# A change to a kernel

A Trainium2 kernel in raw Bass. Each change is traced through the code before it is run; then its result is given, and at the end why.

## The inputs

From the reference program:

~~~python
D_MODEL = 1024
BATCH = 1
SEQ = 512
DEPTH = 1
CHUNK = 64
SB_BLOCK = 128
SB_HEADS = 8
SB_HEAD_DIM = 64
SB_WIDTH = SB_HEADS * SB_HEAD_DIM
RET_HEADS = 8
RET_QK_DIM = 64
RET_V_DIM = 128
RET_QK_WIDTH = RET_HEADS * RET_QK_DIM
RET_V_WIDTH = RET_HEADS * RET_V_DIM
IN_COLS = 3 * SB_WIDTH + 2 * RET_QK_WIDTH + 2 * RET_V_WIDTH
N_BRANCHES = 2
ROPE_BASE = 10000.0
N_GROUPS = 4
EXPERTS_PER_GROUP = 4
N_EXPERTS = N_GROUPS * EXPERTS_PER_GROUP
TOP_K_IN_GROUP = 2
D_FF_EXPERT = 512
EPS = 1e-6
HEAD_DIM = 64
MIX_WIDTH = D_MODEL
N_HEADS_A = (MIX_WIDTH // 2) // HEAD_DIM
N_HEADS_B = (MIX_WIDTH // 2) // HEAD_DIM
D_NOPE = HEAD_DIM
D_ROPE = HEAD_DIM // 2
KV_RANK = 2 * HEAD_DIM
V_DIM = HEAD_DIM
IDX_HEADS = 8
IDX_DIM = HEAD_DIM
TOPK_MAX = 256
Q_BLOCK = 128
DILATED_PATTERNS = ((128, 1), (512, 4), (2048, 16))
CROSS_HEADS = 4
CROSS_HEAD_DIM = D_MODEL // CROSS_HEADS
MEM_TOKENS = 256
D_FF = 4 * D_MODEL
ROPE_THETA = 10000.0
NORM_EPS = 1e-6
_drawn_inputs = setup_inputs
def setup_inputs(seed=0):
    out = dict(first_inputs(seed))
    for name, value in second_inputs(seed + 1).items():
        if name != "x":
            out[name + "_2"] = value
    return out
def setup_inputs(seed=0):
    import zlib
    import numpy as np
    out = dict(_drawn_inputs(seed))
    spreads = {}
    factors = {'b_gate': 3.686,
     'ret_norm_g': 3.066,
     'b_group_router': 3.861,
     'b_expert_router': 4.508,
     'norm_mix_g_2': 3.004,
     'kv_norm_g_2': 8.0,
     'norm_cross_g_2': 8.0,
     'norm_mem_g_2': 8.0,
     'norm_mlp_g_2': 9.664,
     'norm_final_g_2': 7.425}
    for name, (base, spread) in spreads.items():
        noise = np.random.default_rng([zlib.crc32(name.encode()), seed]).standard_normal(out[name].shape)
        drawn = base * np.exp(spread * noise) if base else spread * noise
        out[name] = __import__('jax').numpy.asarray(drawn.astype(out[name].dtype))
    for name, factor in factors.items():
        out[name] = (out[name] * factor).astype(out[name].dtype)
    return out
~~~

## The kernel

This version passes the check below. Parts that the changes do not touch are left out, as marked.

~~~python
import numpy as np
import concourse.bass as bass
from concourse import mybir
F32 = mybir.dt.float32
FR = mybir.dt.float32r
I32 = mybir.dt.int32
U32 = mybir.dt.uint32
ACT = mybir.ActivationFunctionType
ALU = mybir.AluOpType
AX = mybir.AxisListType
P = 128
D = 1024
S = 512
KT = D // P
TB = S // P
HEADS = 8
HD = 64
RV = 128
NG, NE = 4, 16
NR = NG + NE
FF = 512
MEM = 256
CH_HEADS, CH_DIM = 4, 256
TOPK = min(256, S // 4)
FREQ = HD // 2
FREQ_R = 16
EPS = 1e-6
BIG = 1e30
CHUNK_COLS = 2048
RING = 2
MOE_RING = 12
MOE_AHEAD = 6
MOE_HI = 4
PAIRS = NE // 2
SEG = {512: 0, 384: 512, 128: 896, 256: 1024}
SPAN = 1280
NR_WIDE = 32
COLS = {}
_at = 0
for _name, _n in [("mix", KT), ("bgate", 2 * KT), ("ret", KT), ("ffn", KT), ("end1", KT), ("mix2", KT), ("kv", 1),
                  ("cross", KT), ("mem", KT), ("mlp", KT), ("eps", 1)]:
    COLS[_name] = _at
    _at += _n
N_COLS = _at
LAYERS = [("sb_q", 2), ("sb_k", 2), ("sb_v", 2), ("ret_v", 4), ("ret_q", 2), ("ret_k", 2),
          ("gate_sb", 4), ("sb_out", 2), ("ret_g", 4), ("gate_ret", 4), ("ret_out", 4), ("out", 4),
          ("k_mem", 4),
          ("keys", 1), ("q_idx", 2), ("q_nope", 2), ("q_rope", 1),
          ("q_b", 2), ("k_b", 2), ("v_b", 2), ("out2", 4), ("q_cross", 4),
          ("o_cross", 4), ("up0", 4)]
TILES_OF = {"keys": 3, "sb_v": 8, "sb_out": 8, "ret_v": 16, "v_b": 8}
FIRST_CHUNK, FIRST_TILE = {}, {}
_c = _t = 0
for _name, _n in LAYERS:
    FIRST_CHUNK[_name], FIRST_TILE[_name] = _c, _t
    _c += _n
    _t += TILES_OF.get(_name, 2 * _n)
N_CHUNKS = _c
N_OF = dict(LAYERS)
def build(nc, d):
    BASE = 16512
    def at(name, kb, shape, dt=F32):
        return nc.alloc_sbuf_tensor_at(name, shape, dt, offset=BASE + int(kb * 1024))
    def sem(name):
        return nc.alloc_semaphore(name)
# ... lines 66 to 71 stand in the diff
    y_lo = at("y_lo", 96, [P, KT, S], FR)
    res = at("res", 112, [P, KT, S])
    ident = at("ident", 128, [P, P])
    neg_tri = at("neg_tri", 128.5, [P, P])
    neg_ones = at("neg_ones", 129, [P, P])
    ones = at("ones", 129.5, [P, P])
    before = at("before", 130, [P, P])
    cos64 = at("cos64", 130.5, [P, S])
    sin64 = at("sin64", 132.5, [P, S])
    cos32 = at("cos32", 134.5, [P, S])
    sin32 = at("sin32", 136.5, [P, S])
    cols = at("cols", 138.5, [P, N_COLS])
    def col(name, i=0):
        return cols[:, COLS[name] + i:COLS[name] + i + 1]
    psum = nc.alloc_psum_tensor("psum", [P, 8, 512], F32)
    flat = psum[:, :, :].rearrange("p b n -> p (b n)")
    raw_landed = [sem(f"raw_landed{b}") for b in range(RING)]
    hi_ready = sem("hi_ready")
    lo_ready = sem("lo_ready")
    tile_done = sem("tile_done")
    bank_free = sem("bank_free")
    consts_landed = sem("consts_landed")
    def load_chunk(sp, c, i=0):
        if isinstance(c, int) and c >= N_CHUNKS:
            return
        if c >= RING:
            sp.wait_ge(lo_ready, c - 1 + RING * i)
        sp.dma_start(raw[c % RING][:, :], d["w_dense"][c + RING * i]).then_inc(raw_landed[c % RING], 16)
    def split_hi(act, c, tiles_before, i=0, ti=0):
        if c >= N_CHUNKS:
            return
        if c >= RING:
            act.wait_ge(tile_done, tiles_before + ti)
        act.wait_ge(raw_landed[c % RING], 16 * (c // RING + 1) + 16 * i)
        act.activation(w_hi[c % RING][:, :], raw[c % RING][:, :], ACT.Copy).then_inc(hi_ready, 1)
    def split_lo(pool, c, i=0):
        if c >= N_CHUNKS:
            return
        pool.wait_ge(hi_ready, c + 1 + RING * i)
        pool.tensor_tensor(w_lo[c % RING][:, :], raw[c % RING][:, :], w_hi[c % RING][:, :].bitcast(F32),
                           ALU.subtract).then_inc(lo_ready, 1)
    def loop(eng, n, body):
        if n == 1:
            body(0)
        else:
            with eng.Fori(0, n) as i:
                body(i)
    def turns(name):
        n = N_OF[name]
        return (n // 2, 2) if n % 2 == 0 else (1, 1)
    def per_chunk(name):
        return TILES_OF.get(name, 2 * N_OF[name]) // N_OF[name]
    def dense_sync(sp, name, after=None):
        n, k = turns(name)
        c0 = FIRST_CHUNK[name]
        def body(i):
            for b in range(k):
                load_chunk(sp, c0 + 4 + b, i)
                if after:
                    after(b)
        loop(sp, n, body)
    def dense_pool(pool, name, after=None, halves_first=False, splits=2):
        n, k = turns(name)
        c0 = FIRST_CHUNK[name]
        def body(i):
            for b in range(k):
                if after and not halves_first:
                    after(pool, i, b)
                if b < splits:
                    split_lo(pool, c0 + 2 + b, i)
                if after and halves_first:
                    after(pool, i, b)
        loop(pool, n, body)
    def dense_act(act, name, evac=None, hooks=None, ahead=True, tile_hooks=None, splits=2):
        n, k = turns(name)
        c0, t0, per = FIRST_CHUNK[name], FIRST_TILE[name], per_chunk(name)
        if evac and t0:
            act.wait_ge(bank_free, t0 + 4)
        def body(i):
            for b in range(k):
# ... lines 152 to 176 left out
    def three_pass(pe, out, lh, ll, rh, rl, first, last, **more):
        pe.matmul(out, lh, rh, start=first, stop=False, **more)
        pe.matmul(out, lh, rl, start=False, stop=False, **more)
        return pe.matmul(out, ll, rh, start=False, stop=last, **more)
# ... lines 181 to 185 left out
    def dense_pe(pe, name, ah, al, n_tok=S, kts=KT, hooks=None,
# ... lines 187 to 189 left out
        def body(i):
            for b in range(k):
                slot = (c0 + b) % RING
                wh = w_hi[slot][:, :].rearrange("p (m k n) -> p m k n", k=kts, n=P)
                wl = w_lo[slot][:, :].rearrange("p (m k n) -> p m k n", k=kts, n=P)
# ... lines 195 to 200 left out
                for m, kt in steps:
                    j = per * b + m
                    bank = (t0 + j) % 4
# ... lines 204 to 209 left out
                    mm = three_pass(pe, psum[:, bank, 0:n_tok], wh[:, m, kt, :], wl[:, m, kt, :],
# ... lines 211 to 222 left out
    def dense_rows(pe, name, ah, al, hooks=None, norm=None):
        c0, t0 = FIRST_CHUNK[name], FIRST_TILE[name]
        for b in range(2):
            slot = (c0 + b) % RING
            wh, wl = (w[slot][:, :].rearrange("p (k n) -> p k n", n=S) for w in (w_hi, w_lo))
            pe.wait_ge(lo_ready, c0 + b + 1)
            for m in range(TB):
                bank = (t0 + m) % 4
                if b == 0:
                    pe.wait_ge(bank_free, t0 + m + 1)
                for k in range(4):
# ... lines 234 to 236 left out
                    mm = three_pass(pe, psum[:, bank, :], ah[:, kt, m * P:(m + 1) * P], al[:, kt, m * P:(m + 1) * P],
                                    wh[:, k, :], wl[:, k, :], kt == 0, kt == KT - 1)
# ... lines 239 to 245 left out
    class Norm:
        def __init__(self, tag, x, gain, temps_kb, n_tok=S, hi=None, lo=None, out=None, bank=0,
                     rstd_kb=None, y_kb=None, sums=True, deferred=False, more_sq=()):
            self.x, self.gain, self.n, self.hi, self.lo, self.out, self.bank = x, gain, n_tok, hi, lo, out, bank
# ... lines 250 to 291 left out
        def act_root(self, act):
            act.wait_ge(n_summed, self.u + 1)
            act.activation(self.rms[:, :], psum[:, self.bank, 0:self.n], ACT.Sqrt, scale=1.0 / D, bias=col("eps"))\
# ... lines 295 to 347 left out
        def pe(self, pe):
            pe.wait_ge(n_added, (KT - 1) * (self.u + 1))
            pe.matmul(psum[:, self.bank, 0:self.n], ones[:, :], self.sum[:, :], start=True, stop=True)\
# ... lines 351 to 395 left out
    norm1 = Norm("norm1", res, "mix", 152, hi=x_hi, lo=x_lo, bank=4, more_sq=(144, 146, 148, 150, 164, 166))
    u_hi = at("x_gained_hi", 168, [P, KT, S], FR)
    u_lo = at("x_gained_lo", 184, [P, KT, S], FR)
# ... lines 399 to 405 left out
    tri_r, minus_r, ident_r = (at(n, 140 + i / 2, [P, P], FR) for i, n in enumerate(("neg_tri_r", "neg_ones_r", "ident_r")))
    hide_r = at("hide_r", 141.5, [P, 2, P], FR)
# ... lines 408 to 435 left out
    def norm_qkv_vector(dve):
        dve.wait_ge(cols_landed, 16)
        def first_low(part, high, low):
            dve.wait_ge(high, 1)
            k4 = slice(4 * part, 4 * part + 4)
            dve.tensor_tensor(by_k(w_lo[0])[:, :, k4, :], by_k(raw[0])[:, :, k4, :],
                              by_k(w_hi[0])[:, :, k4, :].bitcast(F32), ALU.subtract).then_inc(low, 1)
# ... lines 443 to 456 left out
        for kt in range(4):
            x_low(kt)
        first_low(1, hi_ready, lo_ready)
        for kt in range(4, KT):
            x_low(kt)
        for kt in range(1, 5):
            norm1.add_square(dve, kt)
        split_lo(dve, 1)
        for kt in range(5, KT):
# ... lines 466 to 484 left out
    def norm_qkv_scalar(act):
        act.wait_ge(cols_landed, 16)
        act.sem_inc(bank_free, 4)
        norm1.warm_up(act)
        def first_high(part, done):
            k4 = slice(4 * part, 4 * part + 4)
            act.activation(by_k(w_hi[0])[:, :, k4, :], by_k(raw[0])[:, :, k4, :], ACT.Copy).then_inc(done, 1)
        def norm_high(kt):
            norm1.wait_scaled(act, kt + 1)
            act.activation(x_hi[:, kt, :], norm1.y[kt % 3][:, :], ACT.Copy).then_inc(n_high, 1)
        def x_high(kt):
            act.wait_ge(x_landed[kt // 2], 16)
            act.activation(u_hi[:, kt, :], res[:, kt, :], ACT.Copy, scale=col("mix", kt)).then_inc(u_high, 1)
        act.wait_ge(first_landed, 16)
        first_high(0, first_high_done)
        for kt in range(4):
            x_high(kt)
        act.wait_ge(raw_landed[0], 16)
        first_high(1, hi_ready)
        for kt in range(4, KT):
            x_high(kt)
        for kt in range(5):
            norm1.square(act, kt)
        split_hi(act, 1, 0)
        for kt in range(5, KT):
            norm1.square(act, kt)
        split_hi(act, 2, 2)
        norm1.act_root(act)
        for kt in range(3):
            norm_high(kt)
        split_hi(act, 3, 4)
        for kt in range(3, KT):
            norm_high(kt)
        dense_act(act, "sb_k")
        dense_act(act, "sb_v", lambda e, i, j, bank: j >= TB and e.activation(
            sb_v[:, j - TB, :], psum[:, bank, :], ACT.Copy).then_inc(bank_free, 2))
    def norm_qkv_tensor(pe):
        pe.wait_ge(fills, 2)
        for _ in range(18):
            pe.matmul(psum[:, 7, 0:P], ones[:, :], ones[:, :], start=True, stop=True)
        class FirstParts:
            def wait_split(self, pe, n):
                pe.wait_ge(u_low, n)
                if n == 1:
                    pe.wait_ge(first_low_done, 1)
                if n == 5:
                    pe.wait_ge(lo_ready, 1)
        dense_pe(pe, "sb_q", u_hi, u_lo, norm=FirstParts(), by_parts=True, tile_hooks={2: lambda: norm1.pe(pe)})
        dense_pe(pe, "sb_k", u_hi, u_lo)
        dense_rows(pe, "sb_v", x_hi, x_lo, norm=norm1)
    za = [at(f"sb_log{b}", 168 + 5 * b, [P, SPAN]) for b in range(2)]
    zw = [at(f"sb_weight{b}", 178 + 5 * b, [P, SPAN]) for b in range(2)]
    Z = [flat[:, 1536 * b:1536 * b + SPAN] for b in range(2)]
    l_hi = at("sb_log_hi", 88, [P, SPAN], FR)
    l_lo = at("sb_log_lo", 104, [P, SPAN], FR)
    ret_v = at("ret_v", 190, [P, TB, D])
    s_hi = at("sb_sums_hi", 206, [P, 3 * P], FR)
    s_sum, s_lo = at("sb_sums", 188, [P, 3 * P]), at("sb_sums_lo", 142.5, [P, 3 * P], FR)
    s_added, s_high, s_low = sem("sb_sums_added"), sem("sb_sums_high"), sem("sb_sums_low")
    z_done, z_abs, z_exp, z_ln, l_done, l_high, l_low, c_done, w_done, y_done, y_high, y_low = (
        sem("sb_" + n) for n in ("scores", "abs", "exp", "ln", "softplus", "logs_high", "logs_low", "logs",
                                 "weights", "values", "high", "low"))
    V_C, V_T = FIRST_CHUNK["ret_v"], FIRST_TILE["ret_v"]
    FIRST_V = 3
    TILES_V = {0: 2, 1: 2, 2: 2, 3: 2, 4: 1, 5: 2, 6: 1, 7: 1}
    UPTO_V = [FIRST_V + sum(TILES_V[g] for g in range(h + 1)) for h in range(HEADS)]
    def tiles_of(h):
        return range(UPTO_V[h] - TILES_V[h], UPTO_V[h])
    SECOND_V = [tiles_of(h)[1] for h in range(HEADS) if TILES_V[h] == 2]
    def span(j):
        n = S - P * j
        return SEG[n], n
    moved = [sem(f"rotated_moved{b}") for b in range(2)]
    OTHER_ROWS = 64
    sb_other = [at(f"sb_other{b}", kb, [P, 2, 3 * P]) for b, kb in enumerate((93, 109))]
    def other_rows(sp, g):
        for r in (0, HD):
            home, other = slice(r, r + HD), slice(HD - r, P - r)
            for i, t in enumerate((sb_k, sb_q)):
                sp.dma_start(sb_other[g % 2][other, i, :], t[home, g, P:S]).then_inc(moved[g % 2], 16)
# ... lines 565 to 572 stand in the diff
                pe.wait_ge(bank_free, V_T + j + 3)
# ... lines 574 to 581 stand in the diff
            if h >= 2:
                pe.wait_ge(w_done, h - 1)
            if h % 2 == 0:
                pe.wait_ge(moved[g % 2], OTHER_ROWS * (g // 2 + 1))
            for j in (1, 0, 2, 3):
                o, n = span(j)
                if j == 0:
                    r = HD * (h % 2)
                    keys, queries = sb_k[r:r + HD, g, 0:P], sb_q[r:r + HD, g, :]
                else:
                    r = HD * (1 - h % 2)
                    keys = sb_other[g % 2][r:r + HD, 0, (j - 1) * P:j * P]
                    queries = sb_other[g % 2][r:r + HD, 1, (j - 1) * P:3 * P]
                pe.matmul(Z[h % 2][:, o:o + n], keys, queries, start=(j != 3), stop=False, skip_group_check=True)
            pe.matmul(Z[h % 2][:, 0:P], ident_r[:, :], hide_r[:, 0, :], start=False, stop=True, skip_group_check=True)
            firsts = Z[h % 2][:, S:S + 2 * 3 * P].rearrange("p (b n) -> p b n", b=2)[:, :, 0:P]
            pe.matmul(firsts, ident_r[:, :], hide_r[:, :, :], start=False, stop=True, skip_group_check=True)
            o = SEG[2 * P]
            pe.matmul(Z[h % 2][:, o:o + P], ident_r[:, :], hide_r[:, 0, :], start=False, stop=True,
                      skip_group_check=True).then_inc(z_done, 1)
        def logs(h):
            def last(j, n):
                o, w = span(j)
                return Z[h % 2][:, o + w - n:o + w]
            for part, ready, sums, summed in ((l_hi, l_high, s_hi, s_high), (l_lo, l_low, s_lo, s_low)):
                pe.wait_ge(ready, h + 1)
                for j in range(TB):
                    o, n = span(j)
                    pe.matmul(Z[h % 2][:, o:o + n], tri_r[:, :], part[:, o:o + n], start=False, stop=True,
                              skip_group_check=True)
                pe.wait_ge(summed, h + 1)
                for j in range(TB - 1):
                    o, n = span(j + 1)
                    mm = pe.matmul(last(j, n)[:, 0:P], minus_r[:, :], part[:, o:o + P], start=False, stop=True,
                                   skip_group_check=True)
                pe.matmul(last(1, P), minus_r[:, :], sums[:, 0:P], start=False, stop=True, skip_group_check=True)
                mm = pe.matmul(last(0, 2 * P), minus_r[:, :], sums[:, P:3 * P], start=False, stop=True,
                               skip_group_check=True)
            mm.then_inc(c_done, 1)
        def values(p):
            pe.wait_ge(w_done, 2 * p + 2)
            if p >= 1:
                pe.wait_ge(y_low, p)
            pe.wait_ge(bank_free, V_T + 4 + max(j + 1 for j in SECOND_V if j < UPTO_V[min(2 * p + 1, HEADS - 1)]))
            for j in range(TB):
                o, n = span(j)
                for h in (2 * p, 2 * p + 1):
                    r = HD * (h % 2)
                    mm = pe.matmul(psum[r:r + HD, 6, S - n:S], sb_v[:, j, h * HD:(h + 1) * HD], zw[h % 2][:, o:o + n],
                                   start=(j == 0), stop=(j == TB - 1), skip_group_check=True)
            mm.then_inc(y_done, 1)
        ret_v_tile(0)
        pe.wait_ge(bank_free, V_T + 4)
        pe.wait_ge(rounded, 4)
        scores(0)
        ret_v_tile(1)
        scores(1)
        ret_v_tile(2)
        for h in range(HEADS):
            logs(h)
            if h >= 2 and h % 2 == 0:
                values(h // 2 - 1)
            for j in tiles_of(h):
                if j in SECOND_V and h >= 2:
                    pe.wait_ge(y_low, h // 2)
                ret_v_tile(j)
            if h + 2 < HEADS:
                scores(h + 2)
        values(HEADS // 2 - 1)
# ... lines 651 to 658 stand in the diff
                dve.wait_ge(l_low, h - 1)
            dve.tensor_scalar(za[h % 2][:, :].bitcast(I32), Z[h % 2].bitcast(I32), 0x7fffffff, None, ALU.bitwise_and)               .then_inc(z_abs, 1)
        def softplus(h):
            dve.wait_ge(z_ln, h + 1)
            dve.scalar_tensor_tensor(out=za[h % 2][:, :], in0=Z[h % 2], scalar=0.0, in1=za[h % 2][:, :],
                                     op0=ALU.max, op1=ALU.add).then_inc(l_done, 1)
        def sums(h):
            z = za[h % 2]
            l1, l2, l3 = (z[:, span(j)[0]:span(j)[0] + span(j)[1]] for j in (1, 2, 3))
            dve.wait_ge(l_done, h + 1)
            if h:
                dve.wait_ge(s_high, h)
                dve.wait_ge(s_low, h)
            dve.tensor_tensor(s_sum[:, 0:P], l2[:, P:2 * P], l3, ALU.add).then_inc(s_added, 1)
            dve.tensor_tensor(s_sum[:, P:2 * P], l1[:, P:2 * P], l2[:, 0:P], ALU.add).then_inc(s_added, 1)
            dve.wait_ge(s_added, 3 * h + 1)
            dve.tensor_tensor(s_sum[:, 2 * P:3 * P], l1[:, 2 * P:3 * P], s_sum[:, 0:P], ALU.add).then_inc(s_added, 1)
        def logs_low(h):
            dve.wait_ge(l_high, h + 1)
            dve.tensor_tensor(l_lo[:, :], za[h % 2][:, :], l_hi[:, :].bitcast(F32), ALU.subtract).then_inc(l_low, 1)
            dve.wait_ge(s_high, h + 1)
            dve.tensor_tensor(s_lo[:, :], s_sum[:, :], s_hi[:, :].bitcast(F32), ALU.subtract).then_inc(s_low, 1)
        def low(p):
            dve.wait_ge(y_high, p + 1)
            dve.tensor_tensor(y_lo[:, p, :], psum[:, 6, :], y_hi[:, p, :].bitcast(F32), ALU.subtract)\
               .then_inc(y_low, 1)
        dve.wait_ge(bank_free, V_T + 4)
        ret_v_out(0)
        size(0)
        ret_v_out(1)
        softplus(0)
        sums(0)
        size(1)
        logs_low(0)
        ret_v_out(2)
        for h in range(HEADS):
            if h + 1 < HEADS:
                softplus(h + 1)
                sums(h + 1)
            if h >= 2 and h % 2 == 0:
                low(h // 2 - 1)
            tiles = list(tiles_of(h))
            ret_v_out(tiles[0])
            if h + 1 < HEADS:
                logs_low(h + 1)
            for j in tiles[1:]:
                ret_v_out(j)
            if h + 2 < HEADS:
                size(h + 2)
        low(HEADS // 2 - 1)
    def sticks_scalar(act):
        def log1p(h):
            act.wait_ge(z_abs, h + 1)
            act.activation(za[h % 2][:, :], za[h % 2][:, :], ACT.Exp, scale=-1.0).then_inc(z_exp, 1)
            act.wait_ge(z_exp, h + 1)
            act.activation(za[h % 2][:, :], za[h % 2][:, :], ACT.Ln, bias=1.0).then_inc(z_ln, 1)
        def logs_high(h):
            act.wait_ge(l_done, h + 1)
            act.activation(l_hi[:, :], za[h % 2][:, :], ACT.Copy).then_inc(l_high, 1)
            act.wait_ge(s_added, 3 * h + 3)
            act.activation(s_hi[:, :], s_sum[:, :], ACT.Copy).then_inc(s_high, 1)
        def weights(h):
            act.wait_ge(c_done, h + 1)
            if h >= 2:
                act.wait_ge(y_done, h // 2)
            act.activation(zw[h % 2][:, :], Z[h % 2], ACT.Exp).then_inc(w_done, 1)
        def high(p):
            act.wait_ge(y_done, p + 1)
            act.activation(y_hi[:, p, :], psum[:, 6, :], ACT.Copy).then_inc(y_high, 1)
        act.preload_act_table_set("natural_log_exp_and_others")
        log1p(0)
        logs_high(0)
        split_at = {min(h for h in range(HEADS) if UPTO_V[h] >= 4 * (b + 1)): b for b in range(4)}
        for h in range(HEADS):
            if h + 1 < HEADS:
                log1p(h + 1)
            if h >= 2 and h % 2 == 0:
                high(h // 2 - 1)
            weights(h)
            if h + 1 < HEADS:
                logs_high(h + 1)
            if h in split_at:
                split_hi(act, V_C + 2 + split_at[h], V_T + 4 * (split_at[h] + 1))
# ... lines 742 to 800 left out
    names3 = ("ret_v", "ret_q", "ret_k", "gate_sb", "sb_out")
    def gate_sync(sp):
        for name in names3:
            to = {"ret_q": ret_q, "ret_k": ret_k}.get(name)
            if name == "ret_v":
# ... lines 806 to 818 left out
    def gate_scalar(act):
        for name in ("ret_q", "ret_k"):
            dense_act(act, name)
        dense_act(act, "gate_sb", lambda e, i, j, bank: e.activation(
            gate[:, bass.ds(4 * i + j, 1), :], psum[:, bank:bank + 1, :], ACT.Sigmoid,
            bias=cols[:, bass.ds(4 * i + j + COLS["bgate"], 1)]).then_inc(bank_free, 1))
        dense_act(act, "sb_out")
    def gate_vector(dve):
        def gated(e, i, j, bank):
            e.wait_ge(tile_done, FIRST_TILE["sb_out"] + j + 1)
            e.tensor_tensor(mix[:, j, :], psum[:, bank, :], gate[:, j, :], ALU.mult).then_inc(bank_free, 1)
# ... lines 830 to 833 left out
    def gate_tensor(pe):
        dense_pe(pe, "ret_q", x_hi, x_lo)
        dense_pe(pe, "ret_k", x_hi, x_lo)
        dense_pe(pe, "gate_sb", x_hi, x_lo)
# ... lines 838 to 867 left out
    def retention_tensor(pe):
        rot1.wait(pe, "ret_k", 1)
        pe.wait_ge(bank_free, FIRST_TILE["ret_g"] + 3)
        def scores(p):
            if p >= 1:
                pe.wait_ge(rp_done, 2 * p)
            def block(h, j):
                r = HD * (h % 2)
                o, n = span(j)
                return pe.matmul(pair_scores(h, o, n), ret_k[r:r + HD, p, j * P:(j + 1) * P], ret_q[r:r + HD, p, j * P:S],
                                 start=(j != 3), stop=True, skip_group_check=True)
# ... lines 879 to 887 left out
        def values(h):
# ... lines 889 to 892 left out
            for j in range(TB):
# ... lines 894 to 896 left out
                mm = pe.matmul(psum[:, 5 + h % 3, S - n:S], ret_v[:, j, h * RV:(h + 1) * RV],
                               prod[h % 3][:, o:o + n], start=(j == 0), stop=(j == TB - 1), skip_group_check=True)
# ... lines 899 to 958 left out
    m_high = at("mem_hi", 88, [P, KT, MEM], FR)
    m_low = at("mem_lo", 104, [P, KT, MEM], FR)
    m_rows = [nc.dram_tensor(f"mem_rows_{n}", [P, KT, MEM], F32).ap() for n in ("hi", "lo")]
    m_stored = sem("mem_rows_stored")
    norm_mem = Norm("norm_mem", mem, "mem", 184, n_tok=MEM, hi=m_high, lo=m_low, bank=7, rstd_kb=140, y_kb=141)
# ... lines 964 to 987 left out
    def mix_scalar(act):
# ... lines 989 to 1004 left out
        dense_act(act, "gate_ret", lambda e, i, j, bank: e.activation(
            gate2[:, bass.ds(4 * i + j, 1), :], psum[:, bank:bank + 1, :], ACT.Sigmoid,
# ... lines 1007 to 1009 left out
        for t in range(KT):
            act.wait_ge(m_add, t + 1)
            act.activation(x_hi[:, t, :], mix[:, t, :], ACT.Copy).then_inc(m_hi, 1)
# ... lines 1013 to 1017 left out
    def mix_vector(dve):
# ... lines 1019 to 1036 left out
        def mix_low(t):
            dve.wait_ge(m_hi, t + 1)
            dve.tensor_tensor(x_lo[:, t, :], mix[:, t, :], x_hi[:, t, :].bitcast(F32), ALU.subtract).then_inc(m_lo, 1)
# ... lines 1040 to 1052 left out
        dve.tensor_reduce(four_sums[:, :], ident[:, :].rearrange("p (g n) -> p n g", n=NR_WIDE), AX.X, ALU.add)
        add_residual(dve, "out", norm2, invert=False)
    def mix_tensor(pe):
        dense_pe(pe, "ret_g", x_hi, x_lo)
        dense_pe(pe, "gate_ret", x_hi, x_lo)
# ... lines 1058 to 1060 left out
        dense_pe(pe, "out", x_hi, x_lo, norm=Parts(m_lo))
# ... lines 1062 to 1105 left out
    ring = [at(f"moe_w{s}", RAW_KB[s], [P, CHUNK_COLS]) for s in range(MOE_RING)]
    ring_lo = [at(f"moe_lo{s}", RAW_KB[s], [P, CHUNK_COLS], FR) for s in range(MOE_RING)]
    ring_hi = [at(f"moe_hi{s}", HI_KB[s], [P, CHUNK_COLS], FR) for s in range(MOE_HI)]
# ... lines 1109 to 1127 left out
    xt_hi = [at(f"moe_xt_hi{b}", 160 + 4 * b, [P, KT, P], FR) for b in range(2)]
    xt_lo = [at(f"moe_xt_lo{b}", 8 + 4 * b, [P, KT, P], FR) for b in range(2)]
    hid = [at(f"moe_h{b}", 140 + 2 * b, [P, FF]) for b in range(2)]
    hidt_hi = [at(f"moe_ht_hi{b}", 168 + 2 * b, [P, FF // P, P], FR) for b in range(2)]
    hidt_lo = [at(f"moe_ht_lo{b}", 172 + 2 * b, [P, FF // P, P], FR) for b in range(2)]
# ... lines 1133 to 1180 left out
    def route_tensor(pe):
        def logits():
            for kt in range(KT):
                pe.wait_ge(hn_ready, kt + 1)
                g = NR_WIDE * (kt % 4)
                mm = pe.matmul(psum[g:g + NR_WIDE, 7, :], w_router[:, kt, :], hn[:, kt, :], start=(kt < 4), stop=(kt >= 4),
                               tile_position=(0, g), skip_group_check=True)
            mm.then_inc(lgt_done, 1)
        def mean_squares():
            pe.wait_ge(n_added, (KT - 1) * (norm2.u + 1))
            for q in range(TB):
                mm = pe.matmul(psum[:, 6, q * P:(q + 1) * P], norm2.sum[:, q * P:(q + 1) * P], ones[:, :],
                               start=(q == 0), stop=(q == TB - 1), skip_group_check=True)
            mm.then_inc(n_summed, 1)
        def logits_by_token():
            pe.wait_ge(lgt_read, 1)
            pe.wait_ge(n_rooted, norm2.u + 1)
            for q in range(TB):
                mm = pe.matmul(psum[:, 6, q * NR:(q + 1) * NR], lg_t[:, q * P:(q + 1) * P], four_sums[:, 0:NR],
                               start=(q == 0), stop=(q == TB - 1), skip_group_check=True)
            mm.then_inc(lg_done, 1)
        def rows(q):
# ... lines 1203 to 1209 left out
        def ranks_of_tokens():
            pe.wait_ge(both_done, 1)
            flat_both = both[:, :, :].rearrange("p q e -> p (q e)")
            pe.matmul(psum[:, 6, 0:TB * NE], before[:, :], flat_both, start=True, stop=False, skip_group_check=True)
            for q in range(1, TB + 1):
                mm = pe.matmul(psum[:, 6, q * NE:(TB + 1) * NE], ones[:, :], flat_both[:, 0:(TB + 1 - q) * NE], start=False,
                               stop=(q == TB), skip_group_check=True)
# ... lines 1217 to 1227 left out
        rows(0)
        mean_squares()
        logits_by_token()
        dense_pe(pe, "k_mem", m_high, m_low, n_tok=MEM, norm=norm_mem,
                 tile_hooks={0: lambda: rows(1), 1: lambda: [ranks_of_tokens(), rows(2), rows(3)], 2: lists_of_experts,
# ... lines 1233 to 1235 left out
    def route_scalar(act):
        def rows(q):
# ... lines 1238 to 1260 left out
        rows(0)
        act.wait_ge(bank_free, t0 + 4)
        evacuate(0)
        rows(1)
        evacuate(1)
        rows(2)
        rows(3)
# ... lines 1268 to 1284 left out
    def route_vector(dve):
        def first_best(values, top, eq, order, otop, one, nth, n):
            link(dve, dve.tensor_reduce(top, values, AX.X, ALU.max))
            link(dve, dve.tensor_tensor(eq[:, :, :], values, wide(top, [P, TB, n], 2), ALU.is_equal))
            link(dve, dve.tensor_tensor(order[:, :, :], eq[:, :, :], wide(nth, [P, TB, n], 1), ALU.mult))
            link(dve, dve.tensor_reduce(otop[:, :], order[:, :, :], AX.X, ALU.max))
# ... lines 1291 to 1319 left out
        dve.tensor_reduce(cmax[:, :], psum[:, 6, TB * NE:(TB + 1) * NE], AX.X, ALU.max)
# ... lines 1321 to 1325 left out
        for k in range(2):
            ins = dve.tensor_reduce(rank[:, k, :], pick[:, k], AX.X, ALU.add)
# ... lines 1328 to 1354 left out
        link(dve, dve.tensor_reduce(gsum[:, :], gexp[:, :, :], AX.X, ALU.add))
# ... lines 1356 to 1388 left out
    vm_hi, vm_lo = (at(f"v_mem_in_{n}", 16 + 8 * i, [P, KT, MEM], FR) for i, n in enumerate(("hi", "lo")))
# ... lines 1390 to 1392 left out
    def moe_sync(sp):
# ... lines 1394 to 1409 left out
        for t, rows in ((vm_hi, m_rows[0]), (vm_lo, m_rows[1])):
            sp.wait_ge(moe_used, n_rounds * (MOE_RING * PAIRS) + 8)
            sp.dma_start(t[:, :, :].bitcast(F32), rows).then_inc(vm_landed, 16)
# ... lines 1413 to 1451 left out
    def moe_tensor(pe):
# ... lines 1453 to 1455 left out
        def project(n, b, m):
            for kt in range(KT):
                s = 4 * b + 2 * m + kt // 4
                cols512 = slice((kt % 4) * FF, (kt % 4 + 1) * FF)
                if kt % 4 == 0:
                    pe.wait_ge(moe_low, MOE_RING * n + s + 1)
                mm = three_pass(pe, psum[:, 2 * b + m, :], xt_hi[b][:, kt, :], xt_lo[b][:, kt, :],
# ... lines 1463 to 1470 left out
        def down(n, b, half):
# ... lines 1472 to 1476 left out
            for k in range(4):
                cols512 = slice(k * FF, (k + 1) * FF)
                mm = three_pass(pe, psum[:, 4 + half, :], hidt_hi[b][:, k, :], hidt_lo[b][:, k, :],
# ... lines 1480 to 1502 left out
    def v_mem_tensor(pe, s):
        pe.wait_ge(moe_low, rounds_read[0] * (MOE_RING * PAIRS) + s + 1)
        wh, wl = (t[:, :].rearrange("p (m k n) -> p m k n", k=KT, n=P) for t in (ring_hi[s % MOE_HI], ring_lo[s]))
        for m in range(MEM // P):
# ... lines 1507 to 1509 left out
            for kt in range(KT):
                mm = three_pass(pe, psum[:, 7 * (j % 2), 0:2 * P], vm_hi[:, kt, m * P:(m + 1) * P],
                                vm_lo[:, kt, m * P:(m + 1) * P], wh[:, :, kt, :], wl[:, :, kt, :], kt == 0, kt == KT - 1)
# ... lines 1513 to 1611 left out
    def combine_vector(dve):
# ... lines 1613 to 1624 left out
        def low(q):
            dve.wait_ge(y_split, q + 1)
            dve.tensor_tensor(x_lo[:, :, q * P:(q + 1) * P], hy[q % 2][:, :, :],
                              x_hi[:, :, q * P:(q + 1) * P].bitcast(F32), ALU.subtract).then_inc(xq_low, 1)
# ... lines 1629 to 1667 left out
    def combine_scalar(act):
# ... lines 1669 to 1676 left out
        def high(q):
            act.wait_ge(y_scaled, q + 1)
            act.activation(x_hi[:, :, q * P:(q + 1) * P], hy[q % 2][:, :, :], ACT.Copy).then_inc(y_split, 1)
# ... lines 1680 to 1713 left out
    def token_sums(pe, q):
        pe.wait_ge(esq_done, q + 1)
        for kt in range(KT):
            mm = pe.matmul(psum[:, 5, P * q:P * q + P], esq[q % 2][:, kt, :],
                           gw[:, kt, :, :].rearrange("p s n -> p (s n)"), start=(kt == 0 and q == 0),
                           stop=(kt == KT - 1), skip_group_check=True)
# ... lines 1720 to 1777 left out
    def project_sync(sp):
# ... lines 1779 to 1793 left out
        for to, of, n in KEY_SWAPS:
# ... lines 1795 to 1799 left out
        for name in names:
# ... lines 1801 to 1803 left out
            else:
                if name == "q_b":
                    sp.wait_ge(ql_read, HEADS + 1)
                if name == "v_b":
# ... lines 1808 to 1813 left out
                    for r in (0, HD):
                        home, other = slice(r, r + HD), slice(HD - r, P - r)
# ... lines 1816 to 1819 left out
    def project_gpsimd(pool):
# ... lines 1821 to 1833 left out
        for t in (q_a, k_a):
            for rows, odd in ((slice(96, 128), 0), (slice(32, 64), 1)):
                heads = t[rows, :, :].rearrange("p (k c) n -> p k c n", c=2)[:, :, odd]
# ... lines 1837 to 1852 left out
    def project_scalar(act):
# ... lines 1854 to 1891 left out
        dense_act(act, "v_b", lambda e, i, j, bank: j >= TB and e.activation(
            v_b[:, j - TB, :], psum[:, bank, :], ACT.Copy,
# ... lines 1894 to 1909 left out
        for kt in range(KT // 2):
# ... lines 1911 to 1914 left out
        for kt in range(KT // 2, KT):
# ... lines 1916 to 1961 left out
    def project_tensor(pe):
# ... lines 1963 to 1966 left out
        def keys(m, half):
            slot = KEYS_C % RING
            wh = w_hi[slot][:, :].rearrange("p (m k n) -> p m k n", k=KT, n=P)
            wl = w_lo[slot][:, :].rearrange("p (m k n) -> p m k n", k=KT, n=P)
            n = slice(2 * P * half, 2 * P * half + 2 * P)
            for kt in range(KT):
                mm = three_pass(pe, psum[:, (KEYS_T + m) % 4, n], wh[:, m, kt, :], wl[:, m, kt, :],
                                x_hi[:, kt, n], x_lo[:, kt, n], kt == 0 and half == 0, kt == KT - 1, skip_group_check=True)
# ... lines 1975 to 1991 left out
        dense_pe(pe, "q_idx", x_hi, x_lo)
# ... lines 1993 to 1998 left out
        dense_pe(pe, "q_nope", x_hi, x_lo)
# ... lines 2000 to 2015 left out
        for name in ("q_rope", "q_b", "k_b"):
            if name != "k_b":
                pe.wait_ge(ql_read, HEADS // 2 if name == "q_rope" else HEADS)
            dense_pe(pe, name, x_hi, x_lo)
        pe.wait_ge(li_relu, len(INDEX))
        dense_rows(pe, "v_b", x_hi, x_lo, hooks={0: lambda: first_scores(pe)})
# ... lines 2022 to 2042 left out
    def first_scores(pe):
# ... lines 2044 to 2046 left out
        for qt in reversed(range(TB)):
            n = P * (qt + 1)
            out = first_wide if qt == TB - 1 else first_rest[:, SEG[n] - S:SEG[n] - S + n]
            mm = pe.matmul(out, q_a[:, 0, qt * P:(qt + 1) * P], k_a[:, 0, 0:n], start=(qt != 0), stop=True,
                           skip_group_check=True)
            if qt in (TB - 1, 0):
                mm.then_inc(s_done, 1)
    def attend_tensor(pe):
        def scores(h):
            if h == HEADS:
                pe.wait_ge(a_in, 144 + 32)
            for qt in reversed(range(TB)):
                n = P * (qt + 1)
                q = slice(qt * P, (qt + 1) * P)
# ... lines 2061 to 2081 left out
                mm = pe.matmul(out, lhs, rhs, start=(qt != 0), stop=True, skip_group_check=True)
# ... lines 2083 to 2105 left out
        def values(p):
# ... lines 2107 to 2109 left out
            for j in range(TB):
                o, n = span(j)
                for h in (2 * p, 2 * p + 1):
                    r, v = HD * (h % 2), v_a if h < HEADS else v_b
                    mm = pe.matmul(psum[r:r + HD, 7, S - n:S], v[:, j, (h % HEADS) * HD:(h % HEADS + 1) * HD],
                                   prob_t[h % 3][:, o:o + n], start=(j == 0), stop=(j == TB - 1), skip_group_check=True)
# ... lines 2116 to 2241 left out
    norm_cross = Norm("norm_cross", res, "cross", 144, hi=x_hi, lo=x_lo, bank=4, deferred=True)
    norm_mlp = Norm("norm_mlp", res, "mlp", 160, hi=x_hi, lo=x_lo, bank=4, rstd_kb=174, deferred=True)
# ... lines 2244 to 2296 left out
    def cross_stage_vector(dve):
# ... lines 2298 to 2304 left out
        def top(h):
            b = h % 2
            dve.wait_ge(cs_done, COUNTED + h + 1)
            link(dve, dve.tensor_reduce(cmx[b][:, :], cross_z[b].rearrange("p (q n) -> p q n", n=MEM), AX.X, ALU.max))
# ... lines 2309 to 2339 left out
    def cross_stage_tensor(pe):
        def scores(h):
# ... lines 2342 to 2347 left out
            for q in range(TB):
                for half in range(2):
                    mm = pe.matmul(cross_z[b][:, 256 * q:256 * (q + 1)], qc[:, 2 * h + half, q * P:(q + 1) * P],
                                   kc[:, 2 * h + half, :], start=(half == 0 and q % 2 == 0), stop=(half == 1), skip_group_check=True)
# ... lines 2352 to 2374 left out
        dense_pe(pe, "q_cross", x_hi, x_lo, norm=norm_cross,
# ... lines 2376 to 2393 left out
    UP_BANKS = (6, 7) + BANKS_Z
    UP0_C, UP0_T = FIRST_CHUNK["up0"], FIRST_TILE["up0"]
    def f_part(name, kb):
        return at(name, kb, [P, PRODUCTS, MIDDLE], FR)
# ... lines 2398 to 2403 left out
    u_raw = [at(f"mlp_raw{r}", kb, [P, CHUNK_COLS]) for r, kb in enumerate((0, 8, 144, 152))]
    unit_hi = [at(f"unit_hi{b}", kb, [P, CHUNK_COLS], FR) for b, kb in enumerate((16, 24, 176))]
    unit_lo = [at(f"unit_lo{b}", kb, [P, CHUNK_COLS], FR) for b, kb in enumerate((32, 40, 184))]
# ... lines 2407 to 2586 left out
    def mlp_vector(dve):
        def rectified(g, j):
            t = KT * g + j
            if g == 0:
                dve.wait_ge(tile_done, UP0_T + j + 1)
                bank = (UP0_T + j) % 4
            else:
                dve.wait_ge(up_tile, t - KT + 1)
                bank = UP_BANKS[j % 4]
            if t >= 2:
                dve.wait_ge(f_squared, ONCE + t - 1)
            dve.scalar_tensor_tensor(out=f_relu[j % 2][:, :], in0=psum[:, bank, :], scalar=0.0, in1=norm_mlp.rstd[:, :],
# ... lines 2599 to 2630 left out
        def add(g, n, banks, first_row, column, before):
            done = 2 * PRODUCTS * g
            for i in range(2):
# ... lines 2634 to 2636 left out
                rows = res_t[first_row + i][:, column * S:column * S + S]
                dve.tensor_tensor(rows, rows, psum[:, banks[i], :], ALU.add).then_inc(p_added, 1)
# ... lines 2639 to 2680 left out
    def mlp_tensor(pe):
        def rows(first):
# ... lines 2683 to 2690 left out
        def first_rows():
            pe.wait_ge(n_rooted, norm_mlp.u + 1)
            rows(0)
        def up(g):
            for k in range(4):
                U = UNITS * (g - 1) + PRODUCTS + k
                wh, wl = (w[(U + 2) % 3][:, :].rearrange("p (m k n) -> p m k n", k=KT, n=P) for w in (unit_hi, unit_lo))
                pe.wait_ge(lows_done, ONCE + U + 1)
                for m in range(2):
# ... lines 2700 to 2702 left out
                    for kt in range(KT):
                        mm = three_pass(pe, psum[:, UP_BANKS[j % 4], :], wh[:, m, kt, :], wl[:, m, kt, :], x_hi[:, kt, :],
                                        x_lo[:, kt, :], kt == 0, kt == KT - 1)
                    mm.then_inc(up_tile, 1)
        def product(g, n, f, banks, pairs=range(4), begins=False, added=None):
            U = UNITS * g + n
            wh, wl = (w[(U + 2) % 3][:, :].rearrange("p (k n) -> p k n", n=S) for w in (unit_hi, unit_lo))
            pe.wait_ge(lows_done, ONCE + U + 1)
            for i in range(2):
                if added is not None:
                    pe.wait_ge(p_added, 2 * PRODUCTS * g + 2 * added + i + 1)
                rows = slice(i * P, (i + 1) * P)
                for c in pairs:
                    if n < 2:
                        pe.wait_ge(f_low, ONCE + 4 * g + c + 1)
                    mm = three_pass(pe, psum[:, banks[i], :], f_hi[c][:, f, rows], f_lo[c][:, f, rows], wh[:, c, :],
                                    wl[:, c, :], begins and c == 0, c == 3, skip_group_check=True)
# ... lines 2720 to 2731 left out
        dense_pe(pe, "up0", x_hi, x_lo, norm=norm_mlp,
                 hooks={0: lambda: norm_mlp.pe(pe), 1: first_rows, 2: lambda: rows(2)})
# ... lines 2734 to 2805 left out
def _chunks(w, kts=KT):
    k, n = w.shape
    per = CHUNK_COLS // (kts * P)
    w = w.reshape(kts, P, n // (per * P), per, P)
    return np.ascontiguousarray(w.transpose(2, 1, 3, 0, 4)).reshape(-1, P, CHUNK_COLS)
# ... lines 2811 to 2813 left out
def _by_rows(w):
    return w.reshape(2, 4, P, S).transpose(0, 2, 1, 3).reshape(2, P, CHUNK_COLS)
# ... lines 2816 to 2819 left out
def _layout(v):
# ... lines 2821 to 2830 left out
    parts = {
        "sb_q": w_in[:, o[0]:o[1]], "sb_k": w_in[:, o[1]:o[2]], "sb_v": w_in[:, o[2]:o[3]],
        "gate_sb": wg[:, :D], "sb_out": a["w_sb_out"][0],
        "ret_q": w_in[:, o[3] + rh], "ret_k": w_in[:, o[4] + rh], "ret_v": w_in[:, o[5]:o[6]],
# ... lines 2835 to 2845 left out
    def quarters(w):
        q = w.reshape(4, 2, P, 2, S).transpose(1, 3, 2, 0, 4).reshape(2, 2, P, CHUNK_COLS)
# ... lines 2848 to 2854 left out
    def expert(w, k, n):
        return w[0].reshape(NE, 2, k // 256, P, n).transpose(0, 1, 3, 2, 4).reshape(NE, 2, P, CHUNK_COLS)
    ge, ue = expert(a["w_exp_gate"], D, FF), expert(a["w_exp_up"], D, FF)
    de = a["w_exp_down"][0].reshape(NE, 4, P, 2, FF).transpose(0, 3, 2, 1, 4).reshape(NE, 2, P, CHUNK_COLS)
    gu = np.concatenate([ge, ue], axis=1).reshape(PAIRS, 8, P, CHUNK_COLS)
    behind = np.concatenate([_chunks(wkv[:, D:]), np.zeros((MOE_AHEAD - 4, P, CHUNK_COLS), gu.dtype)])[None]
    w_moe = np.concatenate([gu, de.reshape(PAIRS, 4, P, CHUNK_COLS)], axis=1)
# ... lines 2862 to 2928 left out
~~~

## The check

Each version is built for the chip and then run in the instruction-level simulator with its race detector on. The run must end, and the outputs must be finite and agree with the reference within bounds. A version can fail by a data race, a semaphore race, a deadlock, NaN or inf, wrong values, a read of memory that it has not written, or a refusal by the build. The simulator fills memory that was never written with NaN and refuses most reads of bytes that still belong to an earlier tile.

## Change 1, to the kernel above

~~~diff
--- before.py
+++ after.py
@@ -66,6 +66,7 @@
     raw = [at(f"raw{b}", 8 * b, [P, CHUNK_COLS]) for b in range(RING)]
     w_hi = [at(f"w_hi{b}", 16 + 8 * b, [P, CHUNK_COLS], FR) for b in range(RING)]
     w_lo = [at(f"w_lo{b}", 32 + 8 * b, [P, CHUNK_COLS], FR) for b in range(RING)]
+    w_both = at("w_both", 16, [P, 2, RING, CHUNK_COLS], FR)
     x_hi = at("x_hi", 48, [P, KT, S], FR)
     x_lo = at("x_lo", 64, [P, KT, S], FR)
     y_hi = at("y_hi", 80, [P, KT, S], FR)
@@ -565,8 +566,7 @@
     def sticks_tensor(pe):
         def ret_v_tile(j):
             b, m = j // 4, j % 4
-            wh = w_hi[(V_C + b) % RING][:, :].rearrange("p (m k n) -> p m k n", k=KT, n=P)
-            wl = w_lo[(V_C + b) % RING][:, :].rearrange("p (m k n) -> p m k n", k=KT, n=P)
+            wb = w_both[:, :, (V_C + b) % RING, :].rearrange("p s (m k n) -> p s m k n", k=KT, n=P)
             if m == 0:
                 pe.wait_ge(lo_ready, V_C + b + 1)
             if j in SECOND_V:
@@ -574,8 +574,11 @@
             elif j >= 1:
                 pe.wait_ge(bank_free, V_T + j + 4 - (j - 1 in SECOND_V))
             for kt in range(KT):
-                mm = three_pass(pe, psum[:, 6 if j in SECOND_V else 7, 0:2 * P], x_hi[:, kt, m * P:(m + 1) * P], x_lo[:, kt, m * P:(m + 1) * P],
-                                wh[:, :, kt, :], wl[:, :, kt, :], kt == 0, kt == KT - 1)
+                bank, rows = 6 if j in SECOND_V else 7, slice(m * P, (m + 1) * P)
+                pe.matmul(psum[:, bank, :], x_hi[:, kt, rows], wb[:, :, :, kt, :], start=kt == 0, stop=kt == KT - 1,
+                          skip_group_check=True)
+                mm = pe.matmul(psum[:, bank, 0:2 * P], x_lo[:, kt, rows], wb[:, 0, :, kt, :], start=False, stop=kt == KT - 1,
+                               skip_group_check=True)
             mm.then_inc(tile_done, 1)
         def scores(h):
             g = h // 2
@@ -651,8 +654,9 @@
     def sticks_vector(dve):
         def ret_v_out(j):
             dve.wait_ge(tile_done, V_T + j + 1)
-            dve.tensor_copy(ret_v[:, j % 4, 256 * (j // 4):256 * (j // 4) + 256], psum[:, 6 if j in SECOND_V else 7, 0:256])\
-               .then_inc(bank_free, 1)
+            bank = 6 if j in SECOND_V else 7
+            dve.tensor_reduce(ret_v[:, j % 4, 256 * (j // 4):256 * (j // 4) + 256],
+                              psum[:, bank, :].rearrange("p (s n) -> p n s", s=2), AX.X, ALU.add).then_inc(bank_free, 1)
         def size(h):
             dve.wait_ge(z_done, h + 1)
             if h >= 2:
~~~

### Trace

1. The diff, hunk by hunk.
 - Hunk 1 adds `w_both = at("w_both", 16, [P, 2, RING, CHUNK_COLS], FR)`, a second name over SBUF at 16 KB.
 - Hunk 2, in `ret_v_tile`, replaces the views `wh` and `wl` by `wb`, a five-axis view of one ring slot.
 - Hunk 3 replaces `three_pass` into columns 0:256 by two matmuls, one over 512 columns and one over 256, in PSUM bank 6 or 7. `tile_done` stays on the last.
 - Hunk 4, in `ret_v_out`, replaces `tensor_copy` of 256 columns by `tensor_reduce` over 512 columns. `bank_free` stays at one increment.

2. Hunk 1: does the overlay land on the right bytes? One slot is 2048 × 4 = 8 KB. `w_both[:, s, b, :]` starts at 16 + 16s + 8b KB. For (0,0), (0,1), (1,0), (1,1) this gives 16, 24, 32, 40. `w_hi` is at `16 + 8 * b` (16, 24) and `w_lo` at `32 + 8 * b` (32, 40). The overlay ends at 48, where `x_hi` begins, so it takes no new space.

3. Who writes those bytes, and is the second name a problem? Nothing writes under the name `w_both`; `split_hi` writes `w_hi[c % RING]` and `split_lo` writes `w_lo[c % RING]`. Placement is by absolute offset, and other tensors are placed over the same bytes (`moe_xt_lo` at 8 over `raw[1]`). The bytes are written before the read, so neither the NaN fill nor a stale value applies by address. In this kernel `vm_hi`, an FR tensor, is filled through an F32 view by DMA from `m_rows` and then enters matmuls. What a builder does with a name that has no writer is not shown, and stays a small residue.

4. Hunk 2, the view. `w_both[:, :, (V_C + b) % RING, :]` is [128, 2, 2048]. With k=8 and n=128, m is 2. `wb[:, :, :, kt, :]` is [128, 2, 2, 128], or 512 elements per partition. The steps are 4096 (s), 1024 (m) and 1 (n), all inside the 16-bit element step that the Trainium skill gives for SBUF operands. There are three free dims after the partition dim; that page speaks of a 4-D tensor layout, so the pattern fits. Every later step stays in the partition's row of 8192 elements: the largest index, for slot 1, is 4096 + 2048 + 2047 = 8191.

5. Is the readiness wait enough for both halves? At m=0 the code has `pe.wait_ge(lo_ready, V_C + b + 1)`. `split_lo` first does `pool.wait_ge(hi_ready, c + 1)`, so the low part implies the high part. For tiles 0, 4, 8, 12 (b = 0, 1, 2, 3) the wait covers chunk V_C + b, in slot (V_C + b) % 2. Closed by that line.

6. Does a later chunk overwrite a slot being read? `split_hi(act, V_C + 2 + split_at[h], V_T + 4 * (split_at[h] + 1))` waits for `tile_done` at V_T+4 for the chunk that replaces b=0. The increment is now on the `x_lo` matmul, which reads only the high half; the read of `w_lo` is in the matmul before it. The TensorE page says that matmuls start and complete in program order, so `tile_done` also covers the earlier one. `w_lo` is written after `hi_ready`, hence after that wait. Closed.

7. Could the strided read be taken as touching the other slot? For slot 0 it touches 16–24 and 32–40 KB, with `w_hi[1]` between. During b=0, chunk V_C+1 may still be split into slot 1, but the named bytes are disjoint. A detector working on bounding ranges would already trip on `first_low(1, ...)`, which writes k 4..7 of `w_lo[0]` with no wait on `first_low(0, ...)`, which writes k 0..3 of the same interleaved buffer. Byte-exact reading is therefore implied.

8. Hunk 3, arithmetic. For each kt, columns 0:256 get x_hi·w_hi and then x_lo·w_hi; columns 256:512 get x_hi·w_lo. Over kt = 0..7 the sum of the halves is the same three products as `three_pass`. Stationary operands are `x_hi[:, kt, rows]` and `x_lo[:, kt, rows]`, [128, 128], FR as before, and both moving operands are FR. The output is 512 fp32, exactly one 2 KiB bank.

9. Flags. At kt=0 the first matmul has start=True over all 512 columns: it clears the bank's bits, overwrites and sets them. The second has start=False, bits set, so it adds into 0:256. At kt=1..7 both add. At kt=7 the first carries stop=True and the second follows with start=False, stop=True. The PSUM page says `last_mm` has no observable effect, and `skip_group_check=True` is given, the form `logs` also uses to add after a stop. No stale column enters the sum.

10. Is the wider half of the bank owned by someone else? `Z[0]` is flat 0..1279 (banks 0 to 2) and `Z[1]` is 1536..2815 (banks 3 to 5). Bank 7 holds only first-kind tiles here. Bank 6 is shared with `values`, which writes columns S-n:S, all 512 at j=0. A start already cleared the whole bank before the change, but data in 256:512 survived; now it is overwritten. The question is whether `values` data is still needed.

11. Bank 6 traced. `UPTO_V` is 5, 7, 9, 11, 12, 14, 15, 16, so `SECOND_V` is {4, 6, 8, 10, 13}.
 - Tiles 4 and 6 (h=0, 1) precede any `values`.
 - At h=2, `values(0)` is issued, then tile 8 waits `y_low >= 1`: `low(0)`, the last reader, has finished, and it waited for `y_high`.
 - At h=3, tile 10 waits `y_low >= 1`.
 - At h=5, tile 13 waits `y_low >= 2`, after `values(1)` at h=4.
 - In return, `values(0)` waits `bank_free` for V_T + 4 + 7, the read of tile 6 being the seventh; its max covers j=6 from `UPTO_V[1]` = 7. `values(1)` covers tile 10, and `values(2)` at h=6 covers tile 13.
 Every wait is on the whole bank's use, so the extra columns are covered.

12. Bank 7 traced, with `bank_free` at V_T+4 before tile 0 is read. Tile 1 waits V_T+5, tile 0 read. Tile 3 waits V_T+7, tiles 0..2 read. Tile 5 follows a second-kind tile and waits V_T+5+4-1 = V_T+8, tiles 0..3 read, where 3 was the last in bank 7. Tile 15 waits V_T+19, tiles 0..14 read. No matmul meets the reduction in one bank.

13. Hunk 4. The input view `"p (s n) -> p n s"` with s=2 is [128, 256, 2], steps 1 and 256; AX.X reduces s. The output is [128, 256] F32 in `ret_v`. Element n is col n + col 256+n, which pairs hi (m,n) with lo (m,n), both ordered m then n. The form matches `four_sums` in `mix_vector`. There is one PSUM input, the output is fp32, and the engine is VectorE, which may read PSUM. The wait `tile_done >= V_T + j + 1` follows the second kt=7 matmul. No low-precision accumulation arises.

14. Counts: 16 `tile_done` and 16 `bank_free` increments, as before, in the same queue positions. Nothing new can deadlock, and no wait can be met by a different increment.

15. Weighing. No fault is found. The riskiest new access is the write of columns 256:512 in bank 6, closed by `pe.wait_ge(y_low, h // 2)` and the `bank_free` wait in `values`. The residue is the builder's treatment of the aliased name and the three-free-dim moving operand. The forecast is a pass.

Verdict before the run: it passes the check (chance of passing: 86 in 100).

### Result

The version read memory that it had not written, or went out of bounds.

~~~text
RuntimeError: Attempt to read data for sbuf tensor w_both_55 (id: 12) accessed memory that's potentially conflicting with
  - w_hi0_51 (line 63, 
~~~

## Trying a fix

The message refuses a read through `w_both_55` (id 12) because its bytes conflict with `w_hi0_51`; line 63 is the `nc.alloc_sbuf_tensor_at` line inside `at`, and the message is cut after it. `split_hi` and `split_lo` write these bytes as `w_hi` and `w_lo`. Nothing writes `w_both`, yet the matmuls in `ret_v_tile` read through it. The added line `w_both = at("w_both", 16, ...)` set this off: the addresses coincide, but the bytes still belong to the tensors that wrote them. A repair must let writers and readers share one allocation. Defining `w_hi[b]` and `w_lo[b]` as slices of `w_both` does so for every use and keeps the wide operand. The printed `ring` and `ring_lo` overlays are separate stages, not one stage's operand under a second name.

~~~diff
--- before.py
+++ after.py
@@ -65,7 +65,7 @@
         return nc.alloc_semaphore(name)
     raw = [at(f"raw{b}", 8 * b, [P, CHUNK_COLS]) for b in range(RING)]
-    w_hi = [at(f"w_hi{b}", 16 + 8 * b, [P, CHUNK_COLS], FR) for b in range(RING)]
-    w_lo = [at(f"w_lo{b}", 32 + 8 * b, [P, CHUNK_COLS], FR) for b in range(RING)]
     w_both = at("w_both", 16, [P, 2, RING, CHUNK_COLS], FR)
+    w_hi = [w_both[:, 0, b, :] for b in range(RING)]
+    w_lo = [w_both[:, 1, b, :] for b in range(RING)]
     x_hi = at("x_hi", 48, [P, KT, S], FR)
     x_lo = at("x_lo", 64, [P, KT, S], FR)
~~~

Writes and reads now name one tensor, at the same addresses 16, 24, 32 and 40 KB, so the refused read has a writer of its own. No count or space total changes. The printed uses slice, rearrange or bitcast, which a view allows; a left-out line needing a tensor handle likely would not build. Other risks are a range-based race check between slots, or a later fault in the wide matmul or reduction. These weigh less than the evidence for passing. Chance of passing: 85 in 100.

The patched version passed the check.

The run confirms that the views build and that reads through `w_both` are accepted once its writers share the tensor; the patched version was not run on a chip. The wide matmuls and the reduction stay. Addresses, instructions and waits are unchanged, so the patch quiets the check while the program does the same. The try calls the `ring` and `ring_lo` overlays "separate stages"; both lie at `RAW_KB[s]` in the MoE stage. Its remark on left-out lines was a guess.

## Why change 1 failed

The rule comes from the check's text, "refuses most reads of bytes that still belong to an earlier tile": ownership goes by allocated tensor, not by address.

On a chip the addresses are the same and `wait_ge(lo_ready, V_C + b + 1)` follows both splits, so by the code only the checker objects; no chip run shows it. In the passing kernel `wh` and `wl` were views of `w_hi` and `w_lo` themselves.

The trace in hindsight. Step 3 went wrong. It asked the right question, then answered it with "The bytes are written before the read, so neither the NaN fill nor a stale value applies by address", assuming that ownership follows addresses. The check's own text speaks of bytes that belong to an earlier tile, which together with the step's own finding that nothing writes under the new name was enough to see the refusal. The example offered, `vm_hi`, does not bear on it: there the DMA writes `t[:, :, :].bitcast(F32)`, a view of the very tensor that is read. The placement of `moe_xt_lo` over `raw[1]` is likewise reuse in a later stage under a new name, not a read of another tensor's data. Step 15 carried the point only as a "residue".

The address sums of steps 2 and 4, and the bank and semaphore counts of steps 8 to 14, recount correctly, and the patched version keeps those addresses and leaves hunks 2 to 4 unchanged.

To carry over. When a change lays a new SBUF allocation over existing ones in order to read them through one access pattern, check that the writes go through that same allocation; under this check, equal addresses do not make the data readable under a second tensor.
